# A change to a kernel

A Trainium2 kernel in raw Bass for eight cores. Each change is traced through the code before it is run; then its result is given, and at the end why.

## The reference

~~~python
import math
import jax, jax.numpy as jnp
from jax import lax
import numpy as np
D_MODEL = 1024
BATCH = 4
SEQ = 4096
DEPTH = 1
DA_HEADS = 8
DA_HEAD_DIM = D_MODEL // DA_HEADS // 2
DA_V_DIM = 2 * DA_HEAD_DIM
DA_QK_WIDTH = DA_HEADS * 2 * DA_HEAD_DIM
DA_V_WIDTH = DA_HEADS * DA_V_DIM
Q_BLOCK = 128
ML_HEADS = 4
ML_V_DIM = D_MODEL // ML_HEADS
ML_QK_DIM = ML_V_DIM // 2
ML_QK_WIDTH = ML_HEADS * ML_QK_DIM
ML_V_WIDTH = ML_HEADS * ML_V_DIM
ML_CHUNK = 64
CONV_WIDTH = 4
N_BRANCHES = 2
D_FF = 4 * D_MODEL
EPS = 1e-6
SPLIT_SIZES = (DA_QK_WIDTH, DA_QK_WIDTH, DA_V_WIDTH,
               ML_QK_WIDTH, ML_QK_WIDTH, ML_V_WIDTH, 2 * ML_HEADS, ML_V_WIDTH,
               N_BRANCHES * D_MODEL)
D_IN = int(sum(SPLIT_SIZES))
SPLIT_POINTS = [int(s) for s in np.cumsum(SPLIT_SIZES)[:-1]]
def rms_norm(x, g):
    xf = x.astype(jnp.float32)
    y = xf * lax.rsqrt(jnp.mean(xf * xf, axis=-1, keepdims=True) + EPS)
    return (y * g.astype(jnp.float32)).astype(x.dtype)
def head_rms(x):
    return x * lax.rsqrt(jnp.mean(x * x, axis=-1, keepdims=True) + EPS)
def alibi_slopes(n_heads):
    return 2.0 ** (-8.0 * jnp.arange(1, n_heads + 1, dtype=jnp.float32) / n_heads)
def causal_conv(u, w, b):
    S = u.shape[1]
    up = jnp.pad(u, ((0, 0), (CONV_WIDTH - 1, 0), (0, 0)))
    out = sum(up[:, j:j + S] * w[j] for j in range(CONV_WIDTH))
    return out + b
def diff_attention(q, k, v, lam, lam_init, norm_g):
    B, S, _ = q.shape
    f32 = jnp.float32
    q = q.astype(f32).reshape(B, S, DA_HEADS, 2, DA_HEAD_DIM).transpose(0, 2, 3, 1, 4) * (DA_HEAD_DIM ** -0.5)
    k = k.astype(f32).reshape(B, S, DA_HEADS, 2, DA_HEAD_DIM).transpose(0, 2, 3, 1, 4)
    vf = v.astype(f32).reshape(B, S, DA_HEADS, DA_V_DIM).transpose(0, 2, 1, 3)
    lamf = lam.astype(f32)
    lam_full = jnp.exp(jnp.sum(lamf[0] * lamf[1])) - jnp.exp(jnp.sum(lamf[2] * lamf[3])) + lam_init
    slopes = alibi_slopes(DA_HEADS)
    key_pos = jnp.arange(S)
    n_blocks = S // Q_BLOCK
    q_blocks = q.reshape(B, DA_HEADS, 2, n_blocks, Q_BLOCK, DA_HEAD_DIM).transpose(3, 0, 1, 2, 4, 5)
    starts = jnp.arange(n_blocks) * Q_BLOCK
    def one_block(args):
        qb, start = args
        qpos = start + jnp.arange(Q_BLOCK)
        dist = qpos[:, None] - key_pos[None, :]
        causal = dist >= 0
        bias = -slopes[:, None, None] * dist.astype(f32)
        s = jnp.einsum('bhmqd,bhmkd->bhmqk', qb, k) + bias[None, :, None]
        s = jnp.where(causal, s, -jnp.inf)
        p = jax.nn.softmax(s, axis=-1)
        a = p[:, :, 0] - lam_full * p[:, :, 1]
        return jnp.einsum('bhqk,bhkd->bhqd', a, vf)
    o = lax.map(one_block, (q_blocks, starts))
    o = o.transpose(1, 0, 3, 2, 4).reshape(B, S, DA_HEADS, DA_V_DIM)
    o = head_rms(o) * (1.0 - lam_init)
    o = o.reshape(B, S, DA_V_WIDTH) * norm_g.astype(f32)
    return o.astype(v.dtype)
def mlstm(q, k, v, i_pre, f_pre, o_pre, norm_g):
    B, S, _ = q.shape
    f32 = jnp.float32
    nc = S // ML_CHUNK
    def heads(t, d):
        return t.astype(f32).reshape(B, nc, ML_CHUNK, ML_HEADS, d).transpose(1, 0, 3, 2, 4)
    def gates(t):
        return t.astype(f32).reshape(B, nc, ML_CHUNK, ML_HEADS).transpose(1, 0, 3, 2)
    qc = heads(q, ML_QK_DIM) * (ML_QK_DIM ** -0.5)
    kc = heads(k, ML_QK_DIM)
    vc = heads(v, ML_V_DIM)
    ic = gates(i_pre)
    lfc = gates(jax.nn.log_sigmoid(f_pre.astype(f32)))
    causal = jnp.tril(jnp.ones((ML_CHUNK, ML_CHUNK), dtype=bool))
    def step(carry, xs):
        C, n, m = carry
        q_, k_, v_, ig, lf = xs
        b = jnp.cumsum(lf, axis=-1)
        g = b[..., -1]
        logd = b[..., :, None] - b[..., None, :] + ig[..., None, :]
        logd = jnp.where(causal, logd, -jnp.inf)
        inter = b + m[..., None]
        m_t = jnp.maximum(inter, jnp.max(logd, axis=-1))
        sc = jnp.einsum('bhtd,bhsd->bhts', q_, k_) * jnp.exp(logd - m_t[..., None])
        w_inter = jnp.exp(inter - m_t)
        num = w_inter[..., None] * jnp.einsum('bhtd,bhde->bhte', q_, C) + jnp.einsum('bhts,bhse->bhte', sc, v_)
        den = w_inter * jnp.einsum('bhtd,bhd->bht', q_, n) + jnp.sum(sc, axis=-1)
        h = num / jnp.maximum(jnp.abs(den), jnp.exp(-m_t))[..., None]
        log_w = g[..., None] - b + ig
        m_new = jnp.maximum(g + m, jnp.max(log_w, axis=-1))
        w_s = jnp.exp(log_w - m_new[..., None])
        decay = jnp.exp(g + m - m_new)
        C_new = decay[..., None, None] * C + jnp.einsum('bhs,bhsd,bhse->bhde', w_s, k_, v_)
        n_new = decay[..., None] * n + jnp.einsum('bhs,bhsd->bhd', w_s, k_)
        return (C_new, n_new, m_new), h
    init = (jnp.zeros((B, ML_HEADS, ML_QK_DIM, ML_V_DIM), f32),
            jnp.zeros((B, ML_HEADS, ML_QK_DIM), f32),
            jnp.zeros((B, ML_HEADS), f32))
    _, hs = lax.scan(step, init, (qc, kc, vc, ic, lfc))
    h = hs.transpose(1, 0, 3, 2, 4).reshape(B, S, ML_HEADS, ML_V_DIM)
    h = head_rms(h).reshape(B, S, ML_V_WIDTH) * norm_g.astype(f32)
    h = jax.nn.sigmoid(o_pre.astype(f32)) * h
    return h.astype(v.dtype)
def setup_inputs(seed: int = 0) -> dict:
    key = jax.random.key(seed)
    ks = jax.random.split(key, 20)
    nrm = jax.random.normal
    L = DEPTH
    f_bias = jnp.linspace(3.0, 6.0, ML_HEADS)[None, :] + 0.01 * nrm(ks[3], (L, ML_HEADS))
    i_bias = 0.1 * nrm(ks[4], (L, ML_HEADS))
    return {
        "x": nrm(ks[0], (BATCH, SEQ, D_MODEL), jnp.float32),
        "norm_mix_g": 1.0 + 0.02 * nrm(ks[1], (L, D_MODEL)),
        "w_in": nrm(ks[2], (L, D_MODEL, D_IN)) * D_MODEL ** -0.5,
        "b_gates": jnp.concatenate([i_bias, f_bias], axis=-1),
        "conv_w": nrm(ks[5], (L, CONV_WIDTH, 2 * ML_QK_WIDTH)) * CONV_WIDTH ** -0.5,
        "conv_b": 0.01 * nrm(ks[6], (L, 2 * ML_QK_WIDTH)),
        "lam": 0.1 * nrm(ks[7], (L, 4, DA_HEAD_DIM)),
        "da_norm_g": 1.0 + 0.02 * nrm(ks[8], (L, DA_V_WIDTH)),
        "ml_norm_g": 1.0 + 0.02 * nrm(ks[9], (L, ML_V_WIDTH)),
        "b_merge": 0.01 * nrm(ks[10], (L, N_BRANCHES * D_MODEL)),
        "w_branch_a": nrm(ks[11], (L, DA_V_WIDTH, D_MODEL)) * DA_V_WIDTH ** -0.5,
        "w_branch_m": nrm(ks[12], (L, ML_V_WIDTH, D_MODEL)) * ML_V_WIDTH ** -0.5,
        "w_out": nrm(ks[13], (L, D_MODEL, D_MODEL)) * D_MODEL ** -0.5,
        "norm_mlp_g": 1.0 + 0.02 * nrm(ks[14], (L, D_MODEL)),
        "w_ff1": nrm(ks[15], (L, D_MODEL, D_FF)) * D_MODEL ** -0.5,
        "w_ff2": nrm(ks[16], (L, D_FF, D_MODEL)) * D_FF ** -0.5,
        "norm_final_g": 1.0 + 0.02 * nrm(ks[17], (D_MODEL,)),
    }
def reference(x, norm_mix_g, w_in, b_gates, conv_w, conv_b, lam, da_norm_g, ml_norm_g,
              b_merge, w_branch_a, w_branch_m, w_out, norm_mlp_g, w_ff1, w_ff2, norm_final_g):
    for l in range(DEPTH):
        lam_init = 0.8 - 0.6 * math.exp(-0.3 * l)
        h = rms_norm(x, norm_mix_g[l])
        proj = h @ w_in[l]
        da_q, da_k, da_v, ml_q, ml_k, ml_v, ml_if, ml_o, mg = jnp.split(proj, SPLIT_POINTS, axis=-1)
        a_out = diff_attention(da_q, da_k, da_v, lam[l], lam_init, da_norm_g[l])
        qk = jax.nn.silu(causal_conv(jnp.concatenate([ml_q, ml_k], axis=-1), conv_w[l], conv_b[l]))
        ml_qc, ml_kc = jnp.split(qk, [ML_QK_WIDTH], axis=-1)
        if_pre = ml_if + b_gates[l]
        m_out = mlstm(ml_qc, ml_kc, ml_v, if_pre[..., :ML_HEADS], if_pre[..., ML_HEADS:], ml_o, ml_norm_g[l])
        gate = jax.nn.sigmoid(mg + b_merge[l])
        g_a, g_m = jnp.split(gate, [D_MODEL], axis=-1)
        merged = g_a * (a_out @ w_branch_a[l]) + g_m * (m_out @ w_branch_m[l])
        x = x + merged @ w_out[l]
        hm = rms_norm(x, norm_mlp_g[l])
        x = x + jnp.square(jax.nn.relu(hm @ w_ff1[l])) @ w_ff2[l]
    return rms_norm(x, norm_final_g)
~~~

## The kernel

This version passes the check below. Parts that the changes do not touch are left out, as marked.

~~~python
import math
import contextlib
import numpy as np
import concourse.bass as bass
import concourse.mybir as mybir
from concourse.bass_utils import run_bass_kernel_spmd
F32 = mybir.dt.float32
BF16 = mybir.dt.bfloat16
AF = mybir.ActivationFunctionType
ALU = mybir.AluOpType
AX = mybir.AxisListType
S = 4096
D = 1024
NT = 32
NPAIR = 16
# ... lines 16 to 23 left out
    def on(self, inst, k=1):
        inst.then_inc(self.h, k)
        self.n += k
        return self.n
class Arena:
    def __init__(self, big, base, limit):
        self.big = big
        self.off = base
        self.limit = limit
    def take(self, shape, dt):
        n = 1
        for s in shape[1:]:
            n *= s
        esz = 4 if dt == F32 else 2
        nbytes = n * esz
        off = self.off
        self.off += (nbytes + 63) // 64 * 64
        assert self.off <= self.limit, (self.off, self.limit)
        v = self.big[:, off // 2: off // 2 + nbytes // 2]
        if dt == F32:
            v = v.bitcast(F32)
        if len(shape) == 3:
            v = v.rearrange("p (a b) -> p a b", a=shape[1])
        elif len(shape) == 4:
            v = v.rearrange("p (a b c) -> p a b c", a=shape[1], b=shape[2])
        return v
PP_CW = 0
PP_CB = 32
# ... lines 52 to 69 left out
def build():
# ... lines 71 to 82 left out
    kaugd = nc.dram_tensor("kaug", [4, S], F32, kind="ExternalInput").ap()
    qaugd = nc.dram_tensor("qaug", [8, 4, S // 2], F32, kind="ExternalInput").ap()
    out = nc.dram_tensor("out", [S // 2, D], F32, kind="ExternalOutput").ap()
    with contextlib.ExitStack() as es:
        TOT = 205 * 1024
        big = es.enter_context(nc.sbuf_tensor("big", [128, TOT // 2], BF16))
# ... lines 89 to 91 left out
def emit(nc, big, psum, TOT, xl, w_in, w_a, w_m, w_o, w_1, w_2, vb, ppd, cst, mkd, kaugd, qaugd, out):
    pe, dve, act, pool, sp = nc.tensor, nc.vector, nc.scalar, nc.gpsimd, nc.sync
    def sig(name):
        return Sig(nc, name)
    def bank(i):
        return psum[:, i, :]
# ... lines 98 to 103 left out
    CA = Arena(big, 0, 12800)
# ... lines 105 to 111 left out
    small = CA.take([128, 64], F32)
    gbcA = CA.take([128, 1024], F32)
# ... lines 114 to 116 left out
    R3 = R2 + 32768
    T0 = R3 + 32768
    hT = Arena(big, R1, R2).take([128, 8, S], BF16)
    aT = Arena(big, R2, R3).take([128, 8, S // 2], BF16)
    mT = Arena(big, R3, T0).take([128, 8, S // 2], BF16)
    hT5 = hT.rearrange("p k (q e t) -> p k q e t", q=NPAIR, e=2)
    fe = pp[:, PP_FE:PP_FE + 1]
    fo = pp[:, PP_FO:PP_FO + 1]
    v_self = sig('v_self')
    a_self = sig('a_self')
# ... lines 127 to 132 left out
    TA = Arena(big, T0, TOT)
# ... lines 134 to 147 left out
        cst_sp.on(e.dma_start(out=trif, in_=cst[:, 128:256]), 16)
        cst_sp.on(e.dma_start(out=onesf, in_=cst[:, 256:384]), 16)
        cst_sp.on(e.dma_start(out=pp, in_=ppd), 16)
        cst_sp.on(e.dma_start(out=lamb, in_=vb[:, VB_LAM:VB_LAM + 256].partition_broadcast(128)), 16)
        gA_ld.on(e.dma_start(out=gbcA, in_=vb[:, VB_MIX:VB_MIX + 1024].partition_broadcast(128)), 16)
# ... lines 153 to 158 left out
        cst_id.on(e.dma_start(out=identb, in_=cst[:, 0:128]), 16)
        cst_tr.on(e.dma_start(out=trib, in_=cst[:, 128:256]), 16)
        wif_ld.on(e.dma_start(out=Wif, in_=wslice(C_IF, 8)), 16)
# ... lines 162 to 165 left out
    def norm_act(e):
        e.wait_ge(lam_d.h, 2)
        lam_e.on(e.activation(out=small[:, 3:5], in_=small[:, 0:2], func=AF.Exp))
# ... lines 169 to 171 left out
        for i in range(NT):
# ... lines 173 to 177 left out
            e.wait_ge(a_self.h, c)
            c = a_self.on(e.activation(out=sc0[:, 4 * i + 1:4 * i + 2], in_=sc0[:, 4 * i:4 * i + 1],
                                       func=AF.Ln, scale=1.0 / D, bias=EPS))
            e.wait_ge(a_self.h, c)
# ... lines 182 to 186 left out
    def norm_dve(e):
        e.wait_ge(cst_sp.h, 64)
        v_self.on(e.tensor_tensor(out=lamb[:, 0:64], in0=lamb[:, 0:64], in1=lamb[:, 64:128], op=ALU.mult))
        c = v_self.on(e.tensor_tensor(out=lamb[:, 128:192], in0=lamb[:, 128:192], in1=lamb[:, 192:256], op=ALU.mult))
        e.wait_ge(v_self.h, c)
        lam_d.on(e.tensor_reduce(out=small[:, 0:1], in_=lamb[:, 0:64], axis=AX.X, op=ALU.add))
        lam_d.on(e.tensor_reduce(out=small[:, 1:2], in_=lamb[:, 128:192], axis=AX.X, op=ALU.add))
        e.wait_ge(lam_e.h, 1)
        v_self.on(e.scalar_tensor_tensor(out=small[:, 2:3], in0=small[:, 4:5], scalar=-LAM_INIT, in1=small[:, 3:4],
                                         op0=ALU.add, op1=ALU.subtract))
# ... lines 197 to 244 left out
    TA = Arena(big, T0, TOT)
# ... lines 246 to 271 left out
    Cn = v3(TA.take([128, NT * 4], F32))
# ... lines 273 to 279 left out
    og = [TA.take([128, 256], F32) for _ in range(2)]
    hn = TA.take([128, 256], F32)
    mtok = [TA.take([128, 256], BF16) for _ in range(2)]
# ... lines 283 to 288 stand in the diff
    wv_ld = [sig('wv_ld0'), sig('wv_ld1')]
    wo_ld = [sig('wo_ld0'), sig('wo_ld1')]
    g_mm = sig('g_mm')
# ... lines 292 to 300 left out
    q_h = sig('q_h')
# ... lines 302 to 304 left out
    q_o = sig('q_o')
# ... lines 306 to 317 left out
    m_c = sig('m_c')
    m_hp = sig('m_hp')
    m_rs = sig('m_rs')
    m_t = sig('m_t')
    m_tr = sig('m_tr')
    m_o = sig('m_o')
# ... lines 324 to 326 left out
                yield h, p, h * NPAIR + p
    def n_upd(j):
        return j + 1 - (j + 1) // NPAIR
# ... lines 330 to 335 stand in the diff
    def load_qk(e, h):
        for wi, c0 in ((0, C_MQ), (1, C_MK)):
            wqk_ld[h % 2][wi].on(e.dma_start(out=Wqk[h % 2][wi], in_=wslice(c0 + h * 128, 128)), 16)
# ... lines 339 to 341 left out
    def mlstm_pool(e):
        def halo(n):
            h, wi, tb = blk(n)
            tl, up = tail[wi][tb % 2], Uh[n % 3]
# ... lines 346 to 380 left out
    def mlstm_pe(e):
# ... lines 382 to 386 left out
        def qk_mm(n):
            h, wi, tb = blk(n)
# ... lines 389 to 398 left out
        def stage_a(h, p, j):
# ... lines 400 to 412 left out
            if p % 2 == 0:
                e.wait_ge(q_o.h, 16 * h + p + 2)
# ... lines 415 to 435 left out
        def stage_b(h, p, j):
# ... lines 437 to 440 left out
            if j:
                e.wait_ge(m_hp.h, j)
            if p:
                e.wait_ge(m_c.h, n_upd(j - 1))
# ... lines 445 to 456 left out
        def stage_b2(j):
            e.wait_ge(m_t.h, j + 1)
            if j:
                e.wait_ge(m_o.h, j)
# ... lines 461 to 479 left out
    def mlstm_act(e):
        e.wait_ge(g_pre.h, 1)
        c = a_self.on(e.activation(out=tmpg, in_=pre[:, :, 4:8], func=AF.Exp, scale=-1.0))
        e.wait_ge(a_self.h, c)
        g_sp.on(e.activation(out=SPt, in_=tmpg, func=AF.Ln, bias=1.0))
# ... lines 485 to 487 left out
        g_out.on(e.activation(out=As, in_=tmpg, func=AF.Exp))
        g_out.on(e.activation(out=Ct, in_=psB, func=AF.Exp, scale=-1.0, bias=math.log(128.0 ** -0.5)))
        g_out.on(e.activation(out=Gd, in_=psG, func=AF.Exp, scale=-1.0))
        def taps(n):
            h, wi, tb = blk(n)
# ... lines 493 to 496 left out
            if n >= 3:
                e.wait_ge(q_cv.h, n - 2)
                e.wait_ge(q_o.h, n - 2)
# ... lines 500 to 503 left out
            q_t.on(e.activation(out=cacc2[n % 3][:, :, 0:ne, :], in_=ps[:, :, 0:ne, :], func=AF.Identity,
                                scale=pp[:, PP_CW + cc * 4 + 3:PP_CW + cc * 4 + 4], bias=pp[:, PP_CB + cc:PP_CB + cc + 1]))
        def exp_qk(n):
# ... lines 507 to 514 left out
            e.wait_ge(a_self.h, c)
            q_sg.on(e.activation(out=sg_, in_=sg_, func=AF.Exp, scale=-1.0))
        def stage_a(h, p, j):
# ... lines 518 to 522 left out
            for jj in range(2):
                i = 2 * p + jj
                m_va.on(e.activation(out=Va[s][:, jj, 0:256], in_=bank(0)[:, jj * 256:(jj + 1) * 256], func=AF.Copy,
                                     scale=As[:, i, h:h + 1]))
            e.wait_ge(m_og.h, j + 1)
            if j >= 2:
                e.wait_ge(m_t.h, j - 1)
# ... lines 530 to 532 left out
            e.wait_ge(a_self.h, c)
            m_os.on(e.activation(out=og[s], in_=og[s], func=AF.Exp, scale=-1.0))
        def stage_b(h, p, j):
# ... lines 536 to 541 left out
            e.wait_ge(m_hp.h, j + 1)
            c = a_self.on(e.activation(out=junkm, in_=hpre[p % 2], func=AF.Square, accum_out=s_[:, 4:5]))
            e.wait_ge(a_self.h, c)
            c = a_self.on(e.activation(out=s_[:, 5:6], in_=s_[:, 4:5], func=AF.Ln, scale=1.0 / 256, bias=EPS))
            e.wait_ge(a_self.h, c)
            m_rs.on(e.activation(out=s_[:, 6:7], in_=s_[:, 5:6], func=AF.Exp, scale=-0.5))
        def stage_b2(j):
            h, p = j // NPAIR, j % NPAIR
            e.wait_ge(m_tr.h, j + 1)
# ... lines 551 to 570 left out
    def mlstm_dve(e):
        e.wait_ge(g_mm.h, NT)
        e.wait_ge(bg_ld.h, 16)
        g_pre.on(e.tensor_tensor(out=pre, in0=bank(6)[:, 0:256].rearrange("p (i g) -> p i g", g=8),
                                 in1=bg.unsqueeze(1).broadcast_to([128, NT, 8]), op=ALU.add))
        e.wait_ge(g_sp.h, 1)
        g_spd.on(e.tensor_scalar(out=v4(SPp_f)[:, :, 0, :], in0=v4(SPt_f)[:, :, 1, :], scalar1=fe, scalar2=None, op0=ALU.mult))
        g_spd.on(e.tensor_scalar(out=v4(SPp_f)[:, :, 1, :], in0=v4(SPt_f)[:, :, 0, :], scalar1=fo, scalar2=None, op0=ALU.mult))
        g_spd.on(e.tensor_tensor(out=SPs, in0=v4(SPt_f)[:, :, 0, :], in1=v4(SPt_f)[:, :, 1, :], op=ALU.add))
# ... lines 580 to 582 left out
        g_tg.on(e.tensor_tensor(out=tmpg, in0=pre[:, :, 0:4], in1=psB, op=ALU.add))
        def conv_qk(n):
            h, wi, tb = blk(n)
            cc = h if wi == 0 else 4 + h
            e.wait_ge(q_t.h, n + 1)
            e.wait_ge(q_h.h, n + 1)
            ub = Uh[n % 3].rearrange("p q e t -> p (q e) t") if wi else Uh[n % 3][:, :, 0, :]
            ca = cacc2[n % 3].rearrange("p q e t -> p (q e) t") if wi else cacc2[n % 3][:, :, 0, :]
            for t in (2, 1, 0):
                ins = e.scalar_tensor_tensor(out=ca, in0=ub[:, :, t:t + 128], scalar=pp[:, PP_CW + cc * 4 + t:PP_CW + cc * 4 + t + 1],
                                             in1=ca, op0=ALU.mult, op1=ALU.add)
                if t:
                    c = v_self.on(ins)
                    e.wait_ge(v_self.h, c)
                else:
                    q_cv.on(ins)
        def silu_qk(n):
            h, wi, tb = blk(n)
# ... lines 601 to 621 left out
        def stage_b(h, p, j):
            if p < NPAIR - 1:
                e.wait_ge(m_u.h, n_upd(j))
                if n_upd(j) > 1:
                    e.wait_ge(m_c.h, n_upd(j) - 1)
# ... lines 627 to 636 left out
            e.wait_ge(v_self.h, c)
            c = v_self.on(e.scalar_tensor_tensor(out=s_[:, 1:2], in0=bank(4)[:, 256:257], scalar=Cn[:, 2 * p, h:h + 1], in1=s_[:, 0:1],
                                                 op0=ALU.mult, op1=ALU.max))
            e.wait_ge(v_self.h, c)
            c = v_self.on(e.reciprocal(out=s_[:, 2:3], in_=s_[:, 1:2]))
            e.wait_ge(v_self.h, c)
            c = v_self.on(e.tensor_tensor(out=s_[:, 3:4], in0=s_[:, 2:3], in1=c_t, op=ALU.mult))
            e.wait_ge(v_self.h, c)
            if j >= 2:
                e.wait_ge(m_rs.h, j - 1)
            m_hp.on(e.tensor_scalar(out=hpre[p % 2], in0=bank(4)[:, 0:256], scalar1=s_[:, 3:4], scalar2=None, op0=ALU.mult))
        def stage_c(h, p, j):
            s_ = scm[p % 2]
            e.wait_ge(m_os.h, j + 1)
            e.wait_ge(m_hp.h, j + 1)
            e.wait_ge(m_rs.h, j + 1)
# ... lines 653 to 656 left out
            e.wait_ge(v_self.h, c)
            if j >= 2:
                e.wait_ge(m_tr.h, j - 1)
# ... lines 660 to 665 left out
        c = v_self.on(e.tensor_scalar(out=Cn, in0=Ct, scalar1=-1.0, scalar2=None, op0=ALU.mult))
        e.wait_ge(v_self.h, c)
        order = list(pairs())
        stage_a(*order[0])
        for h, p, j in order:
# ... lines 671 to 673 left out
            if j + LEAD - 1 < 64:
                conv_qk(j + LEAD - 1)
            stage_c(h, p, j)
# ... lines 677 to 687 stand in the diff
    rec = TA.take([128, 2, 4], F32)
    ssq = TA.take([128, 4], F32)
    lnq = TA.take([128, 4], F32)
    rsq = TA.take([128, 4], F32)
    assert TA.off <= W0
    TA = Arena(big, W0, TOT)
    Wd0 = [TA.take([128, 8, 128], BF16) for _ in range(4)]
    Wd1 = [TA.take([128, 8, 128], BF16) for _ in range(3)]
    osb = TA.take([128, 2, 4, 129], F32)
    of0 = TA.take([128, 4, 128], F32)
# ... lines 698 to 708 stand in the diff
    t_e = sig('t_e')
    t_av = sig('t_av')
    t_o = sig('t_o')
    t_sq = sig('t_sq')
    t_rs = sig('t_rs')
    t_ab = sig('t_ab')
# ... lines 715 to 726 stand in the diff
    def load_wm(e, dc):
        srcs = (wslice(C_MG + dc * 128, 128), wslice(C_MG + 1024 + dc * 128, 128), wsq(w_a, dc * 128, 128), wsq(w_m, dc * 128, 128))
        for j in range(4):
# ... lines 730 to 764 stand in the diff
                               start=True, stop=(r < 0))
                if r >= 0:
                    ins = e.matmul(bank(bk)[:, c0:c0 + 128], lhsT=identb, rhs=maskb[:, r % 2, :], start=False, stop=True)
                if r < 0:
                    t_s.on(ins)
                elif a:
                    t_s.on(ins, 2)
        def omm(h, m, i):
            T = 80 * h + 4 * m * (m + 1) + i
            r = i - 8 * m
            u0 = r // 2 if r >= 0 else 0
            if i == 0 and (h or m):
                e.wait_ge(t_o.h, 3 * (4 * h + m))
            if r >= 0:
                e.wait_ge(t_e.h, 2 * T + 2)
            for a in range(2):
# ... lines 781 to 848 stand in the diff
            e.wait_ge(t_sq.h, hm + 1)
            return a_self.on(e.activation(out=lnq, in_=ssq, func=AF.Ln, scale=1.0 / 128, bias=EPS))
        def rms_exp(hm, c):
            e.wait_ge(a_self.h, c)
            if hm:
                e.wait_ge(t_ab.h, 4 * hm)
            t_rs.on(e.activation(out=rsq, in_=lnq, func=AF.Exp, scale=-0.5))
        for h in range(8):
            for m in range(4):
                for i in range(8 * m + 8):
                    T = 80 * h + 4 * m * (m + 1) + i
                    c0 = (i - 8 * m) // 2 * 128 if i >= 8 * m else 0
                    if T >= 3:
                        e.wait_ge(t_av.h, T - 2)
                    if i >= 8 * m:
                        e.wait_ge(t_s.h, 2 * T + 2)
                        t_e.on(e.activation(out=Pb[T % 3][:, :, c0:512], in_=psum[:, 2 * (i % 2):2 * (i % 2) + 2, c0:512], func=AF.Exp,
                                            scale=0.125), 2)
                    else:
# ... lines 868 to 937 stand in the diff
    assert TA.off <= W0
    TA = Arena(big, T0 + 32768, W0)
    sg = [TA.take([128, 512], F32) for _ in range(2)]
    t1 = TA.take([128, 512], F32)
    t2 = TA.take([128, 512], F32)
    TA = Arena(big, W0 + 8192, TOT)
    Wm = [Wd0, [TA.take([128, 8, 128], BF16) for _ in range(4)]]
    Wout = [Arena(big, W0 + 16384 * s, TOT).take([128, 8, 512], BF16) for s in range(2)]
# ... lines 946 to 950 left out
    def merge_pool(e):
        wout_ld[1].on(e.dma_start(out=Wout[1], in_=wsq(w_o, 512, 512)), 16)
        for dc in range(8):
# ... lines 954 to 960 left out
            for m in range(4):
                it = 4 * dc + m
                e.wait_ge(c_t.h, 2 * it + 2)
                c_mg.on(e.tensor_tensor(out=mgT[:, dc, m * 512:(m + 1) * 512], in0=t1, in1=t2, op=ALU.add))
    def merge_pe(e):
        for dc in range(8):
            for m in range(4):
                it = 4 * dc + m
                b0 = 4 * (it % 2)
# ... lines 970 to 975 stand in the diff
                        else:
                            e.wait_ge(c_t.h, 2 * (it - 2) + j - 1)
                    for kc in range(8):
                        if j < 2:
                            rhs = hT5[:, kc, 4 * m:4 * m + 4, 0, :]
                        elif j == 2:
                            rhs = aT[:, kc, m * 512:(m + 1) * 512]
                        else:
                            rhs = mT[:, kc, m * 512:(m + 1) * 512]
                        ins = e.matmul(bank(b0 + j), lhsT=Wm[dc % 2][j][:, kc, :], rhs=rhs, start=(kc == 0), stop=(kc == 7))
                    c_mm.on(ins)
    def merge_act(e):
        for it in range(32):
            dc = it // 4
            for j in range(2):
                e.wait_ge(c_mm.h, 4 * it + j + 1)
                if it >= 1:
                    e.wait_ge(c_t.h, 2 * (it - 1) + j + 1)
                c_sg.on(e.activation(out=sg[j], in_=bank(4 * (it % 2) + j), func=AF.Sigmoid,
                                     bias=pp[:, PP_BM + 8 * j + dc:PP_BM + 8 * j + dc + 1]))
    def merge_dve(e):
        for it in range(32):
            for j, tt in ((0, t1), (1, t2)):
                e.wait_ge(c_mm.h, 4 * it + 2 + j + 1)
                e.wait_ge(c_sg.h, 2 * it + j + 1)
                if it >= 1:
                    e.wait_ge(c_mg.h, it)
                c_t.on(e.tensor_tensor(out=tt, in0=bank(4 * (it % 2) + 2 + j), in1=sg[j], op=ALU.mult))
    TA = Arena(big, T0 + 32768, W0)
    xin2 = [TA.take([128, 1024], F32) for _ in range(2)]
    TA = Arena(big, W0 + 8192, W0 + 16384)
# ... lines 1007 to 1022 left out
        gA_ld.on(e.dma_start(out=gbcA, in_=vb[:, VB_MLP:VB_MLP + 1024].partition_broadcast(128)), 16)
        gB_ld.on(e.dma_start(out=gbcB, in_=vb[:, VB_FIN:VB_FIN + 1024].partition_broadcast(128)), 16)
# ... lines 1025 to 1031 left out
    def outp_pe(e):
# ... lines 1033 to 1042 left out
        def proj(t, half):
            if t == 0:
                e.wait_ge(wout_ld[half].h, 16)
            if t >= 2:
                e.wait_ge(o_x1.h, 2 * (t - 2) + half + 1)
# ... lines 1048 to 1057 left out
    def outp_act(e):
# ... lines 1059 to 1062 left out
        for t in range(NPAIR):
            e.wait_ge(o_x1.h, 2 * t + 2)
            c = a_self.on(e.activation(out=junk4, in_=x1[:, t, :], func=AF.Square, accum_out=scw[:, 4 * t:4 * t + 1]))
            e.wait_ge(a_self.h, c)
            c = a_self.on(e.activation(out=scw[:, 4 * t + 1:4 * t + 2], in_=scw[:, 4 * t:4 * t + 1], func=AF.Ln, scale=1.0 / D, bias=EPS))
            e.wait_ge(a_self.h, c)
# ... lines 1069 to 1072 left out
    def outp_dve(e):
# ... lines 1074 to 1077 left out
        def add(t):
            e.wait_ge(x2_ld[t % 2].h, 16 * (t // 2 + 1))
            for half in range(2):
                e.wait_ge(o_mm[half].h, t + 1)
# ... lines 1082 to 1097 left out
    TA = Arena(big, W0 + 16384, TOT)
    Wf = [Arena(big, o, TOT).take([128, 8, 1024], BF16) for o in (R3, R3 + 16384, W0)]
    outt = [TA.take([128, 1024], F32) for _ in range(2)]
    TA = Arena(big, T0 + 32768, W0)
# ... lines 1102 to 1144 left out
    def mlp_pe(e):
        for g in range(4):
# ... lines 1147 to 1159 left out
            for j in range(32):
                t, half = j // 2, j % 2
# ... lines 1162 to 1168 left out
    def mlp_act(e):
# ... lines 1170 to 1176 left out
        for t in range(NPAIR):
            e.wait_ge(f_x.h, 96 + 2 * t + 2)
            c = a_self.on(e.activation(out=junk5, in_=x1[:, t, :], func=AF.Square, accum_out=scf[:, 4 * t:4 * t + 1]))
            e.wait_ge(a_self.h, c)
            c = a_self.on(e.activation(out=scf[:, 4 * t + 1:4 * t + 2], in_=scf[:, 4 * t:4 * t + 1], func=AF.Ln, scale=1.0 / D, bias=EPS))
            e.wait_ge(a_self.h, c)
            f_rs.on(e.activation(out=scf[:, 4 * t + 2:4 * t + 3], in_=scf[:, 4 * t + 1:4 * t + 2], func=AF.Exp, scale=-0.5))
    def mlp_dve(e):
        for g in range(4):
            for j in range(32):
                t, half = j // 2, j % 2
# ... lines 1188 to 1193 left out
                if g == 3 and half == 1:
# ... lines 1195 to 1200 left out
                    f_o.on(e.scalar_tensor_tensor(out=outt[t % 2], in0=x1[:, t, :], scalar=scf[:, 4 * t + 2:4 * t + 3], in1=gbcB,
                                                  op0=ALU.mult, op1=ALU.mult))
    def phase_end(sigs):
        for s in sigs:
            sp.wait_ge(s.h, s.n)
        bar.n += 1
        sp.sem_inc(bar.h, 1)
    def enter(e):
        e.wait_ge(bar.h, bar.n)
    norm_sp(sp), norm_pool(pool), norm_act(act), norm_dve(dve), norm_pe(pe)
    phase_end([n_cpv, n_cpa, n_hb, n_tr, n_rs, v_self, a_self, cst_sp, cst_id, cst_tr])
# ... lines 1212 to 1218 stand in the diff
    phase_end([t_at, t_ab, t_e, t_av, t_tr, v_self, a_self])
    for e in (pe, dve, act, pool):
        enter(e)
    merge_pool(pool), merge_act(act), merge_dve(dve), merge_pe(pe)
    phase_end([c_mg, c_t, c_sg, c_mm])
# ... lines 1224 to 1226 left out
    phase_end([o_cpv, o_cpa, o_hm, o_tr, o_rs, o_x1, a_self, x2_ld[0], x2_ld[1], gA_ld, gB_ld])
# ... lines 1228 to 1276 left out
def _make_aug(c):
# ... lines 1278 to 1282 left out
    for h in range(8):
        sl = 2.0 ** -(h + 1)
# ... lines 1285 to 1324 left out
~~~

## The check

Each version is built for the chip and then run in the instruction-level simulator with its race detector on. The run must end, and the outputs must be finite and agree with the reference within bounds. A version can fail by a data race, a semaphore race, a deadlock, NaN or inf, wrong values, a read of memory that it has not written, or a refusal by the build. The simulator fills memory that was never written with NaN and refuses most reads of bytes that still belong to an earlier tile.

## Change 1, to the kernel above

~~~diff
--- before.py
+++ after.py
@@ -283,6 +283,9 @@
     junkm = TA.take([128, 256], BF16)
     scm = [TA.take([128, 16], F32) for _ in range(2)]
     assert TA.off <= W0
+    mts = nc.dram_tensor("mts", [128, 8, S // 2], BF16, kind="Internal").ap()
+    mt_st = sig('mt_st')
+    mt_ld = sig('mt_ld')
     wif_ld = sig('wif_ld')
     bg_ld = sig('bg_ld')
     wqk_ld = [[sig('wqk_ld%d%d' % (s, w)) for w in range(2)] for s in range(2)]
@@ -330,6 +333,11 @@
     def mlstm_sp(e):
         bg_ld.on(e.dma_start(out=bg, in_=vb[:, VB_BG:VB_BG + 8].partition_broadcast(128)), 16)
         gB_ld.on(e.dma_start(out=gbcB, in_=vb[:, VB_MLG:VB_MLG + 1024].partition_broadcast(128)), 16)
+        for h in range(4):
+            for half in range(2):
+                e.wait_ge(m_o.h, 16 * h + 8 * half + 8)
+                sl = (slice(None), slice(2 * h, 2 * h + 2), slice(1024 * half, 1024 * half + 1024))
+                mt_st.on(e.dma_start(out=mts[sl], in_=mT[sl]), 16)
     LEAD = 6
     def blk(n):
         return n // 16, n % 2, n // 2 % 8
@@ -677,11 +685,12 @@
             if j + LEAD - 2 < 64:
                 silu_qk(j + LEAD - 2)
     TA = Arena(big, T0, TOT)
-    KTa = TA.take([128, S], BF16)
-    KTb = TA.take([128, S], BF16)
-    Vg = TA.take([128, NT, 130], BF16)
-    QTa = TA.take([128, S // 2], BF16)
-    QTb = TA.take([128, S // 2], BF16)
+    SA = Arena(big, R3, T0 + 128)
+    TA = Arena(big, T0 + 128, TOT)
+    def head_set(ar):
+        return (ar.take([128, S], BF16), ar.take([128, S], BF16), ar.take([128, S // 2], BF16), ar.take([128, S // 2], BF16),
+                ar.take([128, NT, 130], BF16))
+    sets = [head_set(SA), head_set(TA)]
     Pb = [TA.take([128, 2, 512], BF16) for _ in range(3)]
     maskb = TA.take([128, 2, 128], BF16)
     abf = TA.take([128, 4, 128], BF16)
@@ -698,11 +707,11 @@
     of1 = TA.take([128, 4, 128], F32)
     Wd = [Wd0, Wd1]
     wm_ld = [[sig('wm_ld%d%d' % (s, j)) for j in range(4)] for s in range(2)]
+    t_z0 = sig('t_z0')
+    t_z1 = sig('t_z1')
     mask_ld = sig('mask_ld')
-    kaug_ld = sig('kaug_ld')
-    qaug_ld = sig('qaug_ld')
+    aug_ld = [sig('aug_ld0'), sig('aug_ld1')]
     wd_ld = [[sig('wd_ld%d%d' % (s, j)) for j in range(3)] for s in range(2)]
-    t_set = sig('t_set')
     t_pj = sig('t_pj')
     t_kv = sig('t_kv')
     t_s = sig('t_s')
@@ -715,12 +724,37 @@
     t_tr = sig('t_tr')
     t_at = sig('t_at')
     PB = [7, 0, 1, 2, 3]
+    POST = {4: -1, 7: 0, 12: 1, 20: 2}
+    GROUP = {}
+    for k in range(24):
+        if k not in POST:
+            GROUP[k] = len(GROUP)
+    CLOSE = {7: 0, 23: 1, 47: 2, 79: 3}
+    def bank7_free(e, h, k):
+        if k < 0:
+            return
+        if k in POST:
+            if 4 * h + POST[k] >= 0:
+                e.wait_ge(t_at.h, 4 * h + POST[k] + 1)
+            else:
+                bank7_free(e, h, k - 1)
+        elif h < 7:
+            g = GROUP[k]
+            e.wait_ge(t_kv.h, 32 * (h + 1) + (2 * g + 2 if g < 12 else 12 + g + 1))
+    def zero_rows(e, z, s):
+        KTa, KTb, QTa, QTb, Vg = s
+        for rows in (KTa[64:128, :], KTb[0:64, :], QTa[64:128, :], QTb[0:64, :]):
+            c = z.on(e.memset(rows.bitcast(F32), 0.0))
+            e.wait_ge(z.h, c)
+        z.on(e.memset(Vg[:, :, 128:129], 1.0))
     def oreg(a, u):
         if u < 3:
             return bank(4 + a)[:, u * 129:(u + 1) * 129]
         return bank(6)[:, a * 129:(a + 1) * 129]
     def attn_sp(e):
         gA_ld.on(e.dma_start(out=gbcA, in_=vb[:, VB_DAG:VB_DAG + 1024].partition_broadcast(128)), 16)
+        e.wait_ge(t_av.h, 80 * 7)
+        mt_ld.on(e.dma_start(out=mT, in_=mts), 16)
     def load_wd(e, h):
         for j, c0 in enumerate((C_Q, C_K, C_V)):
             wd_ld[h % 2][j].on(e.dma_start(out=Wd[h % 2][j], in_=wslice(c0 + h * 128, 128)), 16)
@@ -730,35 +764,39 @@
             wm_ld[dc % 2][j].on(e.dma_start(out=Wm[dc % 2][j], in_=srcs[j]), 16)
     def attn_pool(e):
         mask_ld.on(e.dma_start(out=maskb, in_=mkd.rearrange("p (r q) -> p r q", r=8)[:, 0:2, 0:128]), 16)
-        e.wait_ge(t_set.h, 4)
-        kaug_ld.on(e.dma_start(out=KTa[64:68, :], in_=kaugd), 16)
-        kaug_ld.on(e.dma_start(out=KTb[0:4, :], in_=kaugd), 16)
-        for h in range(8):
-            if h + 1 < 8:
-                if h >= 1:
-                    e.wait_ge(t_pj.h, 20 * h)
-                load_wd(e, h + 1)
-            if h >= 1:
-                e.wait_ge(t_s.h, 160 * h)
-            qaug_ld.on(e.dma_start(out=QTa[64:68, :], in_=qaugd[h]), 16)
-            qaug_ld.on(e.dma_start(out=QTb[0:4, :], in_=qaugd[h]), 16)
+        def load_aug(h):
+            KTa, KTb, QTa, QTb, Vg = sets[h % 2]
+            if h < 2:
+                aug_ld[h % 2].on(e.dma_start(out=KTa[64:68, :], in_=kaugd), 16)
+                aug_ld[h % 2].on(e.dma_start(out=KTb[0:4, :], in_=kaugd), 16)
+            aug_ld[h % 2].on(e.dma_start(out=QTa[64:68, :], in_=qaugd[h]), 16)
+            aug_ld[h % 2].on(e.dma_start(out=QTb[0:4, :], in_=qaugd[h]), 16)
+        load_wd(e, 1)
+        e.wait_ge(t_z0.h, 4)
+        load_aug(0)
+        zero_rows(e, t_z1, sets[1])
+        e.wait_ge(t_z1.h, 5)
+        load_aug(1)
+        for h in range(1, 7):
+            e.wait_ge(t_pj.h, 20 * h)
+            load_wd(e, h + 1)
+            e.wait_ge(t_s.h, 160 * h)
+            load_aug(h + 1)
         e.wait_ge(t_pj.h, 140)
         load_wm(e, 0)
     def attn_pe(e):
         def post2(hm):
             e.wait_ge(t_ab.h, 4 * hm + 4)
-            if hm % 4 == 3 and hm < 31:
-                e.wait_ge(t_kv.h, 32 * (hm // 4 + 1) + 12)
-            elif hm:
-                e.wait_ge(t_at.h, hm)
             for u in range(4):
                 ins = e.transpose(out=bankb(7)[:, u * 128:(u + 1) * 128], in_=abf[:, u, :], identity=identb)
             t_tr.on(ins)
         def smm(h, m, i):
             r = i - 8 * m
             c0 = r // 2 * 128 if r >= 0 else 0
-            if m == 0 and i < 2:
-                e.wait_ge(t_kv.h, 32 * h + 30 + 2 * i)
+            if m == 0 and i == 0:
+                e.wait_ge(t_kv.h, 32 * (h + 1))
+                e.wait_ge(aug_ld[h % 2].h, 64 + 32 * (h // 2))
+            KTa, KTb, QTa, QTb, Vg = sets[h % 2]
             for a, KTx, QTx in ((0, KTa, QTa), (1, KTb, QTb)):
                 bk = 2 * (i % 2) + a
                 ins = e.matmul(bank(bk)[:, c0:512], lhsT=KTx[:, i * 128:(i + 1) * 128], rhs=QTx[:, m * 512 + c0:(m + 1) * 512],
@@ -781,68 +819,71 @@
                 if r < 0:
                     e.wait_ge(t_e.h, 2 * T + a + 1)
                 for u in range(u0, 4):
-                    ins = e.matmul(oreg(a, u), lhsT=Pb[T % 3][:, a, u * 128:(u + 1) * 128], rhs=Vg[:, i, 0:129],
+                    ins = e.matmul(oreg(a, u), lhsT=Pb[T % 3][:, a, u * 128:(u + 1) * 128], rhs=sets[h % 2][4][:, i, 0:129],
                                    start=(i == 0 and (u == 0 or (u == 3 and a == 0))), stop=(i == 8 * m + 2 * u + 1),
                                    skip_group_check=True)
             t_av.on(ins)
+        def group(h, g, q):
+            w = Wd[h % 2]
+            if g < 12:
+                for kc in range(4 * q, 4 * q + 4):
+                    rhs = hT[:, kc, g * 512:(g + 1) * 512] if g < 8 else hT5[:, kc, 4 * (g - 8):4 * (g - 8) + 4, 0, :]
+                    ins = e.matmul(bank(7), lhsT=w[1 if g < 8 else 0][:, kc, :], rhs=rhs, start=(kc == 0), stop=(kc == 7))
+            else:
+                for jj in (2 * q, 2 * q + 1):
+                    i = 4 * (g - 12) + jj
+                    for kc in range(8):
+                        ins = e.matmul(bank(7)[:, jj * 128:(jj + 1) * 128], lhsT=hT[:, kc, i * 128:(i + 1) * 128],
+                                       rhs=w[2][:, kc, :], start=(kc == 0), stop=(kc == 7))
+            if q:
+                t_pj.on(ins)
+        def slot(h, n):
+            k, ph = n // 3, n % 3
+            if k in POST and ph == 0 and 4 * h + POST[k] >= 0:
+                bank7_free(e, h, k - 1)
+                post2(4 * h + POST[k])
+            if k in GROUP and ph < 2 and h < 7:
+                g = GROUP[k]
+                if ph == 0:
+                    bank7_free(e, h, k - 1)
+                    if g in (0, 8, 12):
+                        e.wait_ge(wd_ld[(h + 1) % 2][{0: 1, 8: 0, 12: 2}[g]].h, 16 * ((h + 1) // 2 + 1))
+                group(h + 1, g, ph)
+        e.wait_ge(wd_ld[0][1].h, 16)
+        for tb in range(8):
+            if tb >= 5:
+                e.wait_ge(t_kv.h, 2 * (tb - 5) + 2)
+            for kc in range(8):
+                ins = e.matmul(bank(PB[tb % 5]), lhsT=Wd[0][1][:, kc, :], rhs=hT[:, kc, tb * 512:(tb + 1) * 512],
+                               start=(kc == 0), stop=(kc == 7))
+            t_pj.on(ins)
+        e.wait_ge(wd_ld[0][0].h, 16)
+        for m in range(4):
+            e.wait_ge(t_kv.h, 2 * (m + 3) + 2)
+            for kc in range(8):
+                ins = e.matmul(bank(PB[(m + 3) % 5]), lhsT=Wd[0][0][:, kc, :], rhs=hT5[:, kc, 4 * m:4 * m + 4, 0, :],
+                               start=(kc == 0), stop=(kc == 7))
+            t_pj.on(ins)
+        e.wait_ge(wd_ld[0][2].h, 16)
+        for i4 in range(8):
+            e.wait_ge(t_kv.h, 16 + 2 * i4 if i4 < 5 else 20 + i4)
+            for jj in range(4):
+                i = 4 * i4 + jj
+                for kc in range(8):
+                    ins = e.matmul(bank(PB[(i4 + 2) % 5])[:, jj * 128:(jj + 1) * 128], lhsT=hT[:, kc, i * 128:(i + 1) * 128],
+                                   rhs=Wd[0][2][:, kc, :], start=(kc == 0), stop=(kc == 7))
+            t_pj.on(ins)
+        e.wait_ge(mask_ld.h, 16)
+        tiles = [(m, i) for m in range(4) for i in range(8 * m + 8)]
+        smm(0, 0, 0)
         for h in range(8):
-            sl = h % 2
-            e.wait_ge(wd_ld[sl][1].h, 16 * (h // 2 + 1))
-            for tb in range(8):
-                bk = PB[tb % 5]
-                if tb >= 5:
-                    e.wait_ge(t_kv.h, 32 * h + 2 * (tb - 5) + 2)
-                elif tb == 0 and h:
-                    e.wait_ge(t_at.h, 4 * h - 1)
-                elif tb == 1 and h:
-                    e.wait_ge(t_e.h, 160 * h)
-                for kc in range(8):
-                    ins = e.matmul(bank(bk), lhsT=Wd[sl][1][:, kc, :], rhs=hT[:, kc, tb * 512:(tb + 1) * 512],
-                                   start=(kc == 0), stop=(kc == 7))
-                t_pj.on(ins)
-            if h:
-                post2(4 * h - 1)
-            e.wait_ge(wd_ld[sl][0].h, 16 * (h // 2 + 1))
-            for m in range(4):
-                bk = PB[(m + 3) % 5]
-                if bk == 7:
-                    if h:
-                        e.wait_ge(t_at.h, 4 * h)
-                    else:
-                        e.wait_ge(t_kv.h, 12)
-                else:
-                    e.wait_ge(t_kv.h, 32 * h + 2 * (m + 3) + 2)
-                for kc in range(8):
-                    ins = e.matmul(bank(bk), lhsT=Wd[sl][0][:, kc, :], rhs=hT5[:, kc, 4 * m:4 * m + 4, 0, :],
-                                   start=(kc == 0), stop=(kc == 7))
-                t_pj.on(ins)
-            e.wait_ge(wd_ld[sl][2].h, 16 * (h // 2 + 1))
-            for i4 in range(8):
-                bk = PB[(i4 + 2) % 5]
-                if i4 == 0:
-                    e.wait_ge(t_kv.h, 32 * h + 16)
-                elif i4 < 5:
-                    e.wait_ge(t_kv.h, 32 * h + 16 + 2 * (i4 - 1) + 2)
-                else:
-                    e.wait_ge(t_kv.h, 32 * h + 24 + i4 - 4)
-                for jj in range(4):
-                    i = 4 * i4 + jj
-                    for kc in range(8):
-                        ins = e.matmul(bank(bk)[:, jj * 128:(jj + 1) * 128], lhsT=hT[:, kc, i * 128:(i + 1) * 128],
-                                       rhs=Wd[sl][2][:, kc, :], start=(kc == 0), stop=(kc == 7))
-                t_pj.on(ins)
-            if h == 0:
-                e.wait_ge(mask_ld.h, 16)
-                e.wait_ge(kaug_ld.h, 32)
-            e.wait_ge(qaug_ld.h, 32 * (h + 1))
-            tiles = [(m, i) for m in range(4) for i in range(8 * m + 8)]
-            smm(h, 0, 0)
             for n, (m, i) in enumerate(tiles):
                 if n + 1 < len(tiles):
                     smm(h, *tiles[n + 1])
+                elif h < 7:
+                    smm(h + 1, 0, 0)
+                slot(h, n)
                 omm(h, m, i)
-                if i == 10 and m:
-                    post2(4 * h + m - 1)
         post2(31)
     def attn_act(e):
         def rms_ln(hm):
@@ -868,70 +909,77 @@
                         for a in range(2):
                             e.wait_ge(t_s.h, 2 * T + a + 1)
                             t_e.on(e.activation(out=Pb[T % 3][:, a, :], in_=bank(2 * (i % 2) + a), func=AF.Exp, scale=0.125))
-                    if m and i == 6:
-                        c = rms_ln(4 * h + m - 1)
-                    if m and i == 7:
-                        rms_exp(4 * h + m - 1, c)
-            rms_exp(4 * h + 3, rms_ln(4 * h + 3))
+                    hm = 4 * h + m - 1
+                    if hm >= 0 and i == 6:
+                        c = rms_ln(hm)
+                    if hm >= 0 and i == 7:
+                        rms_exp(hm, c)
+        rms_exp(31, rms_ln(31))
     def attn_dve(e):
         e.wait_ge(gA_ld.h, 32)
         c = v_self.on(e.tensor_scalar(out=gbcA, in0=gbcA, scalar1=1.0 - LAM_INIT, scalar2=None, op0=ALU.mult))
-        v_self.on(e.memset(Vg[:, :, 128:129], 1.0))
-        t_set.on(e.memset(KTa[64:128, :], 0.0))
-        t_set.on(e.memset(KTb[0:64, :], 0.0))
-        t_set.on(e.memset(QTa[64:128, :], 0.0))
-        t_set.on(e.memset(QTb[0:64, :], 0.0))
+        zero_rows(e, t_z0, sets[0])
         e.wait_ge(v_self.h, c)
         def post2(hm):
             h, m = hm // 4, hm % 4
             e.wait_ge(t_tr.h, hm + 1)
             t_at.on(e.tensor_copy(out=aT[:, h, m * 512:(m + 1) * 512], in_=bankb(7)[:, 0:512]))
+        def kv_copy(h, g, bk):
+            KTa, KTb, QTa, QTb, Vg = sets[h % 2]
+            e.wait_ge(t_pj.h, 20 * h + g + 1)
+            if g < 12:
+                da, db = (KTa, KTb) if g < 8 else (QTa, QTb)
+                cols = slice((g % 8) * 512, (g % 8 + 1) * 512)
+                t_kv.on(e.tensor_copy(out=da[0:64, cols], in_=bank(bk)[0:64, :]))
+                t_kv.on(e.tensor_copy(out=db[64:128, cols], in_=bank(bk)[64:128, :]))
+            else:
+                i4 = g - 12
+                t_kv.on(e.tensor_copy(out=Vg[:, 4 * i4:4 * i4 + 4, 0:128], in_=bank(bk).rearrange("p (j d) -> p j d", j=4)))
+        def close(h, m):
+            hm = 4 * h + m
+            e.wait_ge(t_av.h, 80 * h + 4 * (m + 1) * (m + 2))
+            t_o.on(e.tensor_copy(out=osb[:, 0, 0:3, :], in_=bank(4)[:, 0:387].rearrange("p (u d) -> p u d", u=3)))
+            t_o.on(e.tensor_copy(out=osb[:, 1, 0:3, :], in_=bank(5)[:, 0:387].rearrange("p (u d) -> p u d", u=3)))
+            c = t_o.on(e.tensor_copy(out=osb[:, :, 3, :], in_=bank(6)[:, 0:258].rearrange("p (a d) -> p a d", a=2)))
+            e.wait_ge(t_o.h, c)
+            c = v_self.on(e.reciprocal(out=rec, in_=osb[:, :, :, 128]))
+            e.wait_ge(v_self.h, c)
+            c = v_self.on(e.tensor_scalar(out=rec[:, 1, :], in0=rec[:, 1, :], scalar1=small[:, 2:3], scalar2=None, op0=ALU.mult))
+            v_self.on(e.tensor_tensor(out=of0, in0=osb[:, 0, :, 0:128], in1=rec[:, 0, :].unsqueeze(2).broadcast_to([128, 4, 128]),
+                                      op=ALU.mult))
+            e.wait_ge(v_self.h, c)
+            c = v_self.on(e.tensor_tensor(out=of1, in0=osb[:, 1, :, 0:128], in1=rec[:, 1, :].unsqueeze(2).broadcast_to([128, 4, 128]),
+                                          op=ALU.mult))
+            e.wait_ge(v_self.h, c)
+            c = v_self.on(e.tensor_tensor(out=of0, in0=of0, in1=of1, op=ALU.add))
+            e.wait_ge(v_self.h, c)
+            c = v_self.on(e.tensor_tensor(out=of1, in0=of0, in1=of0, op=ALU.mult))
+            e.wait_ge(v_self.h, c)
+            t_sq.on(e.tensor_reduce(out=ssq, in_=of1, axis=AX.X, op=ALU.add))
+        def scale(hm):
+            h = hm // 4
+            e.wait_ge(t_rs.h, hm + 1)
+            if hm:
+                e.wait_ge(t_tr.h, hm)
+            for u in range(4):
+                t_ab.on(e.scalar_tensor_tensor(out=abf[:, u, :], in0=of0[:, u, :], scalar=rsq[:, u:u + 1],
+                                               in1=gbcA[:, h * 128:(h + 1) * 128], op0=ALU.mult, op1=ALU.mult))
+        for g in range(20):
+            kv_copy(0, g, PB[g % 5] if g < 8 else PB[(g - 5) % 5] if g < 12 else PB[(g - 10) % 5])
         for h in range(8):
-            for tb in range(8):
-                bk = PB[tb % 5]
-                e.wait_ge(t_pj.h, 20 * h + tb + 1)
-                t_kv.on(e.tensor_copy(out=KTa[0:64, tb * 512:(tb + 1) * 512], in_=bank(bk)[0:64, :]))
-                t_kv.on(e.tensor_copy(out=KTb[64:128, tb * 512:(tb + 1) * 512], in_=bank(bk)[64:128, :]))
-            if h:
-                post2(4 * h - 1)
-            for m in range(4):
-                bk = PB[(m + 3) % 5]
-                e.wait_ge(t_pj.h, 20 * h + 8 + m + 1)
-                t_kv.on(e.tensor_copy(out=QTa[0:64, m * 512:(m + 1) * 512], in_=bank(bk)[0:64, :]))
-                t_kv.on(e.tensor_copy(out=QTb[64:128, m * 512:(m + 1) * 512], in_=bank(bk)[64:128, :]))
-            for i4 in range(8):
-                bk = PB[(i4 + 2) % 5]
-                e.wait_ge(t_pj.h, 20 * h + 12 + i4 + 1)
-                t_kv.on(e.tensor_copy(out=Vg[:, 4 * i4:4 * i4 + 4, 0:128], in_=bank(bk).rearrange("p (j d) -> p j d", j=4)))
-            for m in range(4):
-                hm = 4 * h + m
-                if m:
-                    post2(hm - 1)
-                e.wait_ge(t_av.h, 80 * h + 4 * (m + 1) * (m + 2))
-                t_o.on(e.tensor_copy(out=osb[:, 0, 0:3, :], in_=bank(4)[:, 0:387].rearrange("p (u d) -> p u d", u=3)))
-                t_o.on(e.tensor_copy(out=osb[:, 1, 0:3, :], in_=bank(5)[:, 0:387].rearrange("p (u d) -> p u d", u=3)))
-                c = t_o.on(e.tensor_copy(out=osb[:, :, 3, :], in_=bank(6)[:, 0:258].rearrange("p (a d) -> p a d", a=2)))
-                e.wait_ge(t_o.h, c)
-                c = v_self.on(e.reciprocal(out=rec, in_=osb[:, :, :, 128]))
-                e.wait_ge(v_self.h, c)
-                c = v_self.on(e.tensor_scalar(out=rec[:, 1, :], in0=rec[:, 1, :], scalar1=small[:, 2:3], scalar2=None, op0=ALU.mult))
-                v_self.on(e.tensor_tensor(out=of0, in0=osb[:, 0, :, 0:128], in1=rec[:, 0, :].unsqueeze(2).broadcast_to([128, 4, 128]),
-                                          op=ALU.mult))
-                e.wait_ge(v_self.h, c)
-                c = v_self.on(e.tensor_tensor(out=of1, in0=osb[:, 1, :, 0:128], in1=rec[:, 1, :].unsqueeze(2).broadcast_to([128, 4, 128]),
-                                              op=ALU.mult))
-                e.wait_ge(v_self.h, c)
-                c = v_self.on(e.tensor_tensor(out=of0, in0=of0, in1=of1, op=ALU.add))
-                e.wait_ge(v_self.h, c)
-                c = v_self.on(e.tensor_tensor(out=of1, in0=of0, in1=of0, op=ALU.mult))
-                e.wait_ge(v_self.h, c)
-                t_sq.on(e.tensor_reduce(out=ssq, in_=of1, axis=AX.X, op=ALU.add))
-                e.wait_ge(t_rs.h, hm + 1)
-                if hm:
-                    e.wait_ge(t_tr.h, hm)
-                for u in range(4):
-                    t_ab.on(e.scalar_tensor_tensor(out=abf[:, u, :], in0=of0[:, u, :], scalar=rsq[:, u:u + 1],
-                                                   in1=gbcA[:, h * 128:(h + 1) * 128], op0=ALU.mult, op1=ALU.mult))
+            for n in range(80):
+                k, ph = n // 3, n % 3
+                if n in (8, 16, 32, 56):
+                    hm = 4 * h + {8: -1, 16: 0, 32: 1, 56: 2}[n]
+                    if hm >= 0:
+                        scale(hm)
+                if k in POST and ph == 0 and 4 * h + POST[k] >= 0:
+                    post2(4 * h + POST[k])
+                if k in GROUP and ph == 1 and h < 7:
+                    kv_copy(h + 1, GROUP[k], 7)
+                if n in CLOSE:
+                    close(h, CLOSE[n])
+        scale(31)
         post2(31)
     TA = Arena(big, T0, TOT)
     mgT = TA.take([128, 8, S // 2], BF16)
@@ -970,6 +1018,8 @@
                 for j in range(4):
                     if m == 0:
                         e.wait_ge(wm_ld[dc % 2][j].h, 16 * (dc // 2 + 1))
+                    if it == 0 and j == 3:
+                        e.wait_ge(mt_ld.h, 16)
                     if it >= 2:
                         if j < 2:
                             e.wait_ge(c_sg.h, 2 * (it - 2) + j + 1)
@@ -1212,7 +1262,7 @@
     for e in (pe, dve, act, pool):
         enter(e)
     mlstm_sp(sp), mlstm_pool(pool), mlstm_act(act), mlstm_dve(dve), mlstm_pe(pe)
-    phase_end([m_o, m_t, m_rs, m_c, q_o, v_self, a_self, m_tr, m_hp, q_h])
+    phase_end([m_o, m_t, m_rs, m_c, q_o, v_self, a_self, m_tr, m_hp, q_h, mt_st])
     for e in (pe, dve, act, pool):
         enter(e)
     attn_sp(sp), attn_pool(pool), attn_act(act), attn_dve(dve), attn_pe(pe)
~~~

### Trace

1. The hunks in order.
 - Setup: new DRAM `mts` and semaphores `mt_st`, `mt_ld`.
 - `mlstm_sp`: eight stores of `mT` slices to `mts`, gated on `m_o`.
 - Arenas: two operand sets, set 0 at R3 (over `mT`) and set 1 at T0+128.
 - Semaphores: `t_z0`, `t_z1` and `aug_ld` replace `t_set`, `kaug_ld` and `qaug_ld`.
 - Helpers: `POST`, `GROUP`, `CLOSE`, `bank7_free`, `zero_rows`. `attn_sp` reloads `mT`.
 - `attn_pool`: aug loads per set, and zeroing of set 1.
 - `attn_pe`: head h+1 is projected through bank 7 during head h's tiles.
 - `attn_act`: the rms of the previous `hm` also runs at m = 0.
 - `attn_dve`: `kv_copy`, `close`, `scale` and `post2` are scheduled by tile number n.
 - `merge_pe` waits on `mt_ld`; `mt_st` joins a phase end.

2. Space. A set is 8192+8192+4096+4096+8320 = 32896 bytes, exactly the 32768+128 between R3 and T0+128. From T0 the rest is 128 + 32896 + 6144 (`Pb`) + 512 + 1024 + 4·64 = 40960. The merge arena takes four 2048-byte tiles from T0+32768 under limit W0, so W0 is at least T0+40960. It fits with nothing to spare.

3. `mT` round trip. Are the stores early? `m_o` is waited as `j` in `stage_b2`, consistent with one increment per pair, and 16h+8·half+8 then covers pairs 0..7 or 0..15 of head h. Its producing lines are left out. `phase_end` waits for `mt_st` at 128 before attention can zero set 0. The reload waits `t_av` 560, when heads 0..6 have finished; head 7 uses set 1, and no aug load or projection targets set 0 after that. Merge waits `mt_ld` 16 before j == 3. Closed.

4. First writes of the sets. Set 0: DVE memsets reach `t_z0` 4, then Pool loads the aug rows. PE waits `aug_ld[0]` 64 (four DMAs). Set 1: Pool waits `t_z1` 5, its ones column included, before `load_aug(1)`, and PE waits `aug_ld[1]` 64. Head 2 waits 96, and its two DMAs start after `t_s` 160, so no partial counts mix. Set 0's ones column precedes the DVE copies whose `t_kv` PE awaits; the Trainium skill gives VectorE a strict FIFO queue. The fp32 view of the zeroed rows has whole words. Closed.

5. Prologue. K group tb ≥ 5 waits 2(tb−5)+2. Q group m reuses group m+3's bank and waits 2(m+3)+2. V group i4 reuses group 7+i4: 16+2·i4 below 5, and 20+i4 after. `kv_copy` banks `PB[g%5]`, `PB[(g-5)%5]`, `PB[(g-10)%5]` match. It ends with `t_kv` at 32, which `smm(0,0,0)` waits for.

6. Bank 7 in the main loop. The 24 slots less four POST entries give 20 groups. Slot 0 has no wait of its own, but `smm(h,0,0)` has waited 32(h+1), so the last copy is done. Slot 5 waits `t_at` 4h after post2(4h−1), or, for h = 0, recurses to group 3 and waits 40. Group 12 ends at 25 within its head, which equals 12+g+1. In head 7 the slots between posts wait for nothing: can post2(28) overwrite bank 7 before post2(27) is copied out? It waits `t_ab` for `scale(28)`, at DVE n = 16, after the DVE copy at n = 12 in the same FIFO. Closed.

7. Reuse of a set. `kv_copy(h+1, 0)` writes the set head h−1 read. It waits for the `t_pj` of slot (h,1), issued after head h−1's last `omm`; the skill says MATMULs complete in program order. `load_wd(h+1)` waits 20h, when head h−1's projections have used that weight slot. Score banks alternate across the head boundary (last i = 31, next i = 0). Closed.

8. DVE schedule for one output block: does `of0` live from `close(hm)` to `scale(hm)`? `CLOSE = {7: 0, 23: 1, 47: 2, 79: 3}` and the scales come at `{8: -1, 16: 0, 32: 1, 56: 2}[n]`.
 - m = 0: close at 7, scale at 16, next close at 23.
 - m = 1: close at 23, scale at 32, next close at 47.
 - m = 2: close at 47, scale at 56, next close at 79.
 - m = 3: close at 79 of head h. The next head's n = 7 runs `close(h+1, 0)` first, and only n = 8 runs `scale(4(h+1)-1)`.

9. Following hm = 3. At head 0, n = 79, `close(0,3)` leaves block 3 in `of0`. At head 1, n = 7, `close(1,0)` executes `tensor_tensor(out=of0, in0=osb[:, 0, :, 0:128], ...)` and the add, so `of0` now holds hm = 4. There is only one `of0`. At n = 8, `scale(3)` waits `t_rs` 4 and reads `in0=of0[:, u, :]`: hm = 4's data, times hm = 3's `rsq`, times head 0's slice of `gbcA`. Post2(3) transposes that into `aT[:, 0, 1536:2048]`. No second copy of block 3 exists. Later, `scale(4)` at n = 16 still finds hm = 4 in `of0`, so that block is right. The fault repeats for hm = 3, 7, ..., 27; hm = 31 is safe, since `scale(31)` follows with no close between.

10. Could this stop or race instead? `ssq` is overwritten by `close(1,0)` after `t_av` 88. That needs the exp of tile 87, which ACT issues after `rms_ln(3)` at i == 6, so `ssq` is read in time. `rsq` for hm = 4 waits `t_ab` 16, given by `scale(3)`. All `of0` accesses are on DVE in queue order with `v_self` waits. PE at n = 12 waits `t_ab` 16, which DVE gives at n = 8. `scale(4)` at n = 16 needs ACT's n = 15, which PE feeds at n = 14. No cycle, and all data are finite.

11. Weight of it. In seven of eight heads the last 512 of each core's 2048 query rows carry another head's output for other rows. The blocks have normalised magnitude around 0.8 before the branch projection, so the error in those rows is of the size of the attention branch itself, far above rounding. Every count and bank order checked closes; the order of close and scale at n = 7 and n = 8 is certain on every schedule. The forecast is a run that ends with finite but wrong outputs.

Verdict before the run: it gives wrong values (chance of passing: 4 in 100).

### Result

The version gave wrong values.

~~~text
output 0 (4, 4096, 1024): relative error 2.642e-01 (under 2e-2 is asked for); farthest at (3, 3074, 110): -0.3621236979961395 for 4.004872798919678
~~~

## Trying a fix

Step 9 of the trace found this fault. Row 3074 of the farthest point (3, 3074, 110) lies in pair 12 (3074 // 256), hence in block m = 3, the damaged one; 2.642e-01 is branch-sized error. `scale(4h-1)` must precede `close(h, 0)`, so its entry moves from 8 to 7.

~~~diff
--- before.py
+++ after.py
@@ -970,6 +970,6 @@
             for n in range(80):
                 k, ph = n // 3, n % 3
-                if n in (8, 16, 32, 56):
-                    hm = 4 * h + {8: -1, 16: 0, 32: 1, 56: 2}[n]
+                if n in (7, 16, 32, 56):
+                    hm = 4 * h + {7: -1, 16: 0, 32: 1, 56: 2}[n]
                     if hm >= 0:
                         scale(hm)
~~~

At n = 7 the loop body runs `scale` before `close`, so `of0` still holds block 4h-1. The risk is a deadlock: `t_rs` comes after ACT's exp of tile 7, which needs `smm` of tile 7 and `t_av` of tile 5. PE issues both by n = 6, waiting at slot 6 only for the DVE copy at n = 4. No count changes. A smaller error hidden under the first remains possible. Chance of passing: 93 in 100.

The patched version passed the check.

The run confirms the new order of `scale` and `close` in the simulator, though the patched version was not run on a chip. The patch cures the fault and keeps the whole change. It gives up slack: `kv_copy` at n = 7 now stands behind the `t_rs` wait. The forecast's slot 6 wait is off that path: `smm(h, *tiles[n + 1])` for tile 7 precedes `slot(h, n)`. Nor does ACT need tile 5's `t_av` there: its wait `T - 2` counts the `omm` calls only up to tile 4 of the head.

## Why change 1 failed

The deciding rule is the queue order, a strict FIFO for VectorE in the Trainium skill ("PSUM — Partial Sum Buffer"): operations on that queue run in the order written, so a single buffer must be read for its old block before the next block is written. Before the change, `close` and `scale` of one block were a single run of lines inside the m loop, so no other block's write to `of0` could come between. The engine order holds on a chip too, so the same wrong rows are to be expected there, but the version was not run on one.

The trace in hindsight. The forecast was right, and steps 8 and 9, which decide the case, hold.

The recount holds for 32896 and 40960 bytes, `t_kv` 32 and 40, `t_at` 4h, `t_av` 88 and 560, `t_ab` 16, and the seven blocks. Step 2's fit follows from the merge arena, but its "nothing to spare" leans on W0, of which only the lower bound T0+40960 is shown, and step 3's stores lean on the `m_o` increments; both are on left-out lines.

The first result already settles that the build accepts the kernel and that it runs to the end. The patched version supports the `mT` round trip and the bank 7 schedule, in the simulator only.

To carry over. When a software pipeline carries a block past the end of an outer iteration, list the writes and reads of each single buffer across that boundary, and check that the next iteration's first write comes after the carried block's last read.
